# A change to a kernel

A Trainium2 kernel in raw Bass. Each change is traced through the code before it is run; then its result is given, and at the end why.

## The inputs

From the reference program:

~~~python
D_MODEL = 1024
BATCH = 1
SEQ = 256
DEPTH = 2
CHUNK = 64
Q_BLOCK = 128
N_A_LAYERS = DEPTH // 2
N_B_LAYERS = DEPTH - N_A_LAYERS
CONV_WIDTH = 31
D_FF = 4 * D_MODEL
N_HEADS = 8
QK_NOPE_DIM = 128
QK_ROPE_DIM = 64
QK_HEAD_DIM = QK_NOPE_DIM + QK_ROPE_DIM
V_HEAD_DIM = 128
Q_LORA_RANK = 384
KV_LORA_RANK = 256
ROPE_BASE = 10000.0
RMS_EPS = 1e-6
LN_EPS = 1e-5
HEAD_DIM = 64
ROPE_DIM = HEAD_DIM // 4
ROPE_THETA = 500000.0
N_FOX_HEADS = 8
N_DSA_HEADS = 8
N_MOBA_HEADS = D_MODEL // HEAD_DIM
DSA_KV_RANK = 128
DSA_NOPE_DIM = HEAD_DIM - ROPE_DIM
DSA_V_DIM = HEAD_DIM
N_IDX_HEADS = 4
IDX_DIM = 64
DSA_TOPK_MAX = 256
MOBA_BLOCK = 256
MOBA_TOPB_MAX = 3
D_FF_2 = 2816
CONV_WIDTH_2 = 3
MOBA_Q_CHUNK = 16
EPS = 1e-6
N_EVEN = (DEPTH + 1) // 2
N_ODD = DEPTH // 2
FOX_WIDTH = N_FOX_HEADS * HEAD_DIM
DSA_WIDTH = N_DSA_HEADS * HEAD_DIM
EVEN_IN_DIM = sum(EVEN_SIZES)
ODD_IN_DIM = 3 * N_MOBA_HEADS * HEAD_DIM
_drawn_inputs = setup_inputs
def setup_inputs(seed=0):
    out = dict(first_inputs(seed))
    for name, value in second_inputs(seed + 1).items():
        if name != "x":
            out[name + "_2"] = value
    return out
def setup_inputs(seed=0):
    import zlib
    import numpy as np
    out = dict(_drawn_inputs(seed))
    spreads = {}
    factors = {'conv_b_pw1': 2.865,
     'conv_ln_b': 2.749,
     'mla_q_norm_g': 3.315,
     'attn_norm_2': 8.0,
     'ffn_norm_2': 8.0,
     'final_norm_2': 2.91,
     'b_fox_f_2': 5.232,
     'g_ckv_2': 8.0,
     'w_uk_2': 2.951,
     'conv_b_2': 8.0}
    for name, (base, spread) in spreads.items():
        noise = np.random.default_rng([zlib.crc32(name.encode()), seed]).standard_normal(out[name].shape)
        drawn = base * np.exp(spread * noise) if base else spread * noise
        out[name] = __import__('jax').numpy.asarray(drawn.astype(out[name].dtype))
    for name, factor in factors.items():
        out[name] = (out[name] * factor).astype(out[name].dtype)
    return out
~~~

## The kernel

This version passes the check below. Parts that the changes do not touch are left out, as marked.

~~~python
from contextlib import ExitStack
import numpy as np
import concourse.bass as bass
from concourse import mybir
P = 128
D = 1024
T = 256
DC = D // P
TT = T // P
D_FF = 4096
FC = D_FF // P
D_FF2 = 2816
GC = D_FF2 // P
TAPS = 31
# ... lines 15 to 19 left out
U_RING = 4
# ... lines 21 to 24 left out
NOPE, ROPE = 128, 64
Q_RANK, KV_RANK = 384, 256
MOBA_HEADS = 16
HD = 64
ROPE2 = 16
IDX_HEADS = 4
TOPK = T // 4
CHUNK = 64
UNIT = 4096
HALF = UNIT // 2
SW = 256.0
SX = 4.0
SF = 1.0
INV = 1.0 / (SW * SX)
# ... lines 39 to 43 left out
RING = 4
# ... lines 45 to 79 left out
SPAN = P + T
# ... lines 81 to 85 left out
STREAM = [("pw1", 4), ("pw2", 2), ("ff1_0", 8), ("ff2_0", 8), ("kv", 1), ("dq", 1), ("ukv", 1), ("uq", 2),
# ... lines 87 to 90 left out
for _name, _n in STREAM:
# ... lines 92 to 94 left out
USED = {2 * FIRST["kv"] + 1: 3 * D - HALF, 2 * FIRST["dq"] + 1: 3 * D - HALF, 2 * FIRST["uq"]: 5 * Q_RANK,
        2 * FIRST["uq"] + 1: 5 * Q_RANK, 2 * FIRST["uq"] + 2: 2 * Q_RANK, 2 * FIRST["uq"] + 3: 1,
        2 * FIRST["even"] + 10: D, 2 * FIRST["even"] + 11: 1}
QUARTER = HALF // 4
SPREAD = {"mla": (1, 2 * FIRST["uq"] + 5, 2)}
def spread(kind, step, last):
# ... lines 101 to 108 stand in the diff
           ("b_cv_1", GC), ("b_fox", HEADS), ("w_uk2", 4 * P), ("w_uv2", HEADS * HD)]
VCOL = {}
VCOLS = 0
for _name, _n in VECTORS:
    VCOL[_name] = VCOLS
    VCOLS += _n
CONSTANTS = [("copies", CPART * PACK), ("ones", P), ("ident", P), ("rms_eps", 1), ("input_eps", 1), ("ln_eps", 1), ("mla_mask", SPAN),
             ("causal", SPAN), ("swap", P), ("swap2", P), ("cos", T), ("sin", T), ("upto", TT * T), ("pick", HEADS), ("freq2", 1), ("sign2", 1),
             ("keep", 1), ("key_rows", 2), ("query_rows", 2)]
CCOL = {}
CCOLS = 0
for _name, _n in CONSTANTS:
    CCOL[_name] = CCOLS
# ... lines 122 to 126 left out
NORM_AT = {}
NORM_CHUNKS = dict(NORMS)
for _i, (_name, _n) in enumerate(NORMS):
    NORM_AT[_name] = _i
def _starts(names):
    at, found = 0, {}
    for name in names:
# ... lines 134 to 143 stand in the diff
ADDED_AT = {_name: (DC - 1) * _i for _i, _name in enumerate(ADDED)}
BY_TOKEN = ("mix_pre_0", "layer_norm", "mix_post_0", "ffn_post_0", "mix_post_1", "ffn_post_1", "attn_0",
            "g_ckv", "attn_1", "final")
SUM_BANK = {"layer_norm": 4, "attn_0": 4}
COLUMN = {"g_ckv": 4}
SPLIT_AT = _starts(["mix_pre_0", "layer_norm", "ffn_pre_0", "mix_pre_1", "kv_norm", "q_norm", "ffn_pre_1", "attn_0",
                    "ffn2_0", "attn_1", "ffn2_1"])
def constants():
# ... lines 152 to 166 left out
    half = ROPE // 2
# ... lines 168 to 197 left out
def conformer_mla_fox_dsa_moba_kernel(nc, w_stream, vec_dram, const_dram, x_dram, pos_dram, out_dram):
    with ExitStack() as ctx:
        def sb(name, shape, dt=F32):
            return ctx.enter_context(nc.sbuf_tensor(name, shape, dt))
        def sem(name):
            return ctx.enter_context(nc.semaphore(name))
        staged = sb("staged", [P, 2, UNIT])
        w_hi = sb("w_hi", [P, 2, UNIT], F16)
        w_lo = sb("w_lo", [P, 2, UNIT], F16)
        vec = sb("vec", [P, VCOLS])
        cst = sb("cst", [P, CCOLS])
        h = sb("h", [P, DC, T])
        m = sb("m", [P, DC, T])
        sq = sb("sq", [P, DC, T])
        xn = sb("xn", [P, DC, T])
        x_hi = sb("x_hi", [P, DC, T], F16)
        x_lo = sb("x_lo", [P, DC, T], F16)
# ... lines 215 to 220 left out
        tmp = sb("tmp", [P, 4, T])
# ... lines 222 to 224 left out
        posi = sb("posi", [P, T], I32)
        scores = sb("scores", [P, 2, SPAN])
        probs = sb("probs", [P, 3, SPAN])
# ... lines 228 to 233 left out
        unused = sb("unused", [P, 1])
# ... lines 235 to 238 left out
        decay_k = sb("decay_k", [P, T])
# ... lines 240 to 243 left out
        LATE_SCALE = stat[:, 2, :]
# ... lines 245 to 249 left out
        glu_parts = probs[:].rearrange("p b n -> p (b n)").bitcast(F16).rearrange("p (b h t) -> p b h t", b=U_RING, h=2)
# ... lines 251 to 258 left out
        early = [[b.rearrange("p c t -> p (c t)") for b in parts]
                 for parts in ((x_hi[:], x_lo[:]), (f_hi[:, DC:2 * DC], f_hi[:, 2 * DC:3 * DC]))]
        EARLY = {2 * FIRST[f"up_{layer}"] + e: early[e] for layer in range(2) for e in range(2)}
        ps = ctx.enter_context(nc.psum_tensor("ps", [P, 8, 512], F32))
        STAT = ps[:, 7, 0:T]
        SPREAD_SCALE = ps[:, 6, 0:T]
        def v(name, i=0, n=1):
            return vec[:, VCOL[name] + i:VCOL[name] + i + n]
# ... lines 267 to 277 stand in the diff
        squared = sem("squared")
        m_squared = sem("m_squared")
# ... lines 280 to 286 stand in the diff
        u_lo_ready = sem("u_lo_ready")
        u_shifted = [sem(f"u_shifted_{b}") for b in range(U_RING)]
# ... lines 289 to 291 left out
        inverted = sem("inverted")
# ... lines 293 to 297 left out
        late_ready = sem("late_ready")
# ... lines 299 to 301 left out
        x_hi_ready = sem("x_hi_ready")
        x_lo_ready = sem("x_lo_ready")
        act_step = sem("act_step")
        dve_step = sem("dve_step")
        h_ready = {n: sem(f"h_ready_{n}") for n in ("mix_0", "ffn_0", "mix_1", "ffn_1", "oute", "down_0",
                                                   "outo", "down_1")}
        product = {n: sem(f"{n}_product") for n, _ in STREAM}
        drained = {n: sem(f"{n}_drained") for n, _ in STREAM if n not in h_ready}
        u_product = [sem(f"u_{i}_product") for i in range(2)]
        u_drained = [sem(f"u_{i}_drained") for i in range(2)]
        for n in ("oute", "outo", "down_0", "down_1"):
            drained[n] = h_ready[n]
# ... lines 314 to 319 stand in the diff
        ln_squared = sem("ln_squared")
        ln_rooted = sem("ln_rooted")
# ... lines 322 to 327 left out
        g_silu = [sem(f"g_silu_{i}") for i in range(2)]
        p_hi_ready = [sem(f"p_hi_ready_{i}") for i in range(2)]
# ... lines 330 to 336 stand in the diff
        m_scaled = sem("m_scaled")
        forget_sum = sem("forget_sum")
# ... lines 339 to 369 left out
        KINDS = {
            "mla": dict(heads=HEADS, latent=HEADS, terms=mla_terms, mask=lambda hd: k("mla_mask"), pair=False,
                        scale=float(NOPE + ROPE) ** -0.5, v=lambda hd, t: val[:, t, P * hd:P * hd + P]),
# ... lines 373 to 396 left out
        def even_place(n):
            return {0: (qT, 8), 1: (qT, 9), 2: (qT, 10), 3: (qT, 11), 4: (kT, 4), 5: (qT, 0), 6: (kT, 0), 7: (qT, 1),
                    8: (kT, 1), 9: (qT, 2), 12: (kT, 2), 13: (qT, 4), 14: (qT, 5), 15: (qT, 6), 18: (qT, 7), 19: (qT, 3),
# ... lines 400 to 426 stand in the diff
                    sp.dma_start(staged[:, u % 2:u % 2 + 1, 0:columns],
                                 w_stream[bass.ds(i * 2 + u, 1), :, 0:columns].rearrange("u p n -> p u n")).then_inc(
                        landed[u % 2], 16)
                with sp.Fori(0, (end - first) // 2) as i:
# ... lines 431 to 434 left out
            def write_glu(c):
                sp.wait_ge(u_lo_ready, c + 1)
                sp.dma_start(u_rows[c], glu_parts[:, c % U_RING, :, :].rearrange("p h t -> p (h t)")).then_inc(
                    u_written[c % 2], 16)
            def spread_glu(c):
                sp.wait_ge(u_written[c % 2], 16 * (c // 2 + 1))
                if c >= U_RING:
                    sp.wait_ge(conv_product, c - U_RING + 1)
                by_group = u_rows[c].rearrange("(r c) n -> c r n", r=PACK)
                for j in range(PACK):
                    sp.dma_start(shifted[c % U_RING].rearrange("p r h t -> p r (h t)")[CPART * j:CPART * j + CPART, :,
                                                                                       0:U_ROW - PACK],
                                 by_group[:, :, j:j + U_ROW - PACK]).then_inc(u_shifted[c % U_RING], 16)
            def early_unit(u):
                sp.wait_ge(lo_split, 2 * u - 2)
                sp.dma_start(staged[:, u % 2, :], w_stream[u]).then_inc(landed[u % 2], 16)
# ... lines 451 to 453 left out
            for c in range(DC):
                if c in (1, 3):
                    early_unit(4 + c // 2)
                if c + 1 < DC:
                    write_glu(c + 1)
# ... lines 459 to 464 stand in the diff
                stream(at, down, UNIT)
                at = down + dict(STREAM)[f"down_{layer}"]
                stream(down, at, D_FF2)
            for c in range(DC):
                sp.wait_ge(out_written, c + 1)
                sp.dma_start(out_dram[:, c, :], xn[:, c, :]).then_inc(stored, 16)
            sp.wait_ge(stored, 16 * DC)
        @block.tensor
        def _(pe):
            def weights(s, o, n):
                return w_hi[:, s, o:o + n], w_lo[:, s, o:o + n]
            def features(out, s, o, kc, xh, xl, fresh=None, home=None):
                for c in range(kc):
                    if fresh:
                        fresh(c)
                    at = slice(o + P * c, o + P * c + P)
                    wh, wl = (home[0][:, at], home[1][:, at]) if home else weights(s, o + P * c, P)
                    pe.matmul(out, wh, xh[:, c, :], start=(c == 0), stop=False)
                    pe.matmul(out, wh, xl[:, c, :], start=False, stop=False)
                    last = pe.matmul(out, wl, xh[:, c, :], start=False, stop=(c == kc - 1))
                return last
# ... lines 486 to 494 left out
            def together(name, n, xh, xl, fresh):
                arrived(2 * FIRST[name] + (n - 1) // 2)
                for c in range(DC):
                    fresh(c)
                    part(name, FIRST[name] % 2, 0, n, DC, xh, xl, c)
# ... lines 500 to 515 left out
            def normed(name):
                def fresh(c):
                    pe.wait_ge(x_lo_ready, SPLIT_AT[name] + c + 1)
                return fresh
# ... lines 520 to 523 left out
            def spread_scale(name, ready, value):
                pe.wait_ge(ready, value)
                o = COLUMN.get(name, 0) + TT
                for t in range(TT):
                    last = pe.matmul(ps[:, 6, P * t:P * t + P], root_col[:, o + t:o + t + 1].to_broadcast([P, P]), k("ident"),
                                     start=True, stop=True)
                last.then_inc(scale_spread, 1)
            def sums(name):
                i = NORM_AT[name]
                n = NORM_CHUNKS[name]
                if i:
                    pe.wait_ge(rooted, i)
                if name in LATE_ADDED:
                    pe.wait_ge(pool_added, (DC - 1) * (LATE_ADDED.index(name) + 1))
                    if name in BY_TOKEN:
                        by_token(6, stat[:, 4, :], True, True).then_inc(summed, 1)
                        return
                    pe.matmul(STAT, k("ones"), stat[:, 4, :], start=True, stop=True).then_inc(summed, 1)
                    return
                if name in ADDED_AT:
                    pe.wait_ge(m_added, ADDED_AT[name] + n - 1)
                    by_token(6, stat[:, 3, :], True, False)
                    if name in POSTS:
                        pe.wait_ge(last_squared, POSTS.index(name) + 1)
                    else:
                        pe.wait_ge(m_squared, ADDED_AT[name] + n)
                    by_token(6, sq[:, 1, :], False, True).then_inc(summed, 1)
                    return
                for c in range(n):
                    pe.wait_ge(squared, SQUARE_AT[name] + c + 1)
                    if name in BY_TOKEN:
                        last = by_token(6, sq[:, c, :], c == 0, c == n - 1)
                    else:
                        last = pe.matmul(STAT, k("ones"), sq[:, c, :], start=(c == 0), stop=(c == n - 1))
                last.then_inc(summed, 1)
# ... lines 559 to 579 left out
            def keep_warm(n, b=5):
                for _ in range(n):
                    pe.matmul(ps[:, b, 0:T], decay_k[:, 0:P], decay_k[:], start=True, stop=True)
# ... lines 583 to 603 left out
            def attention(kind, start=0, stop=None, behind=None):
# ... lines 605 to 608 left out
                for i in range(start, length(kind) + BEHIND_LAG[kind] if behind else stop or length(kind)):
# ... lines 610 to 632 left out
                    if 0 <= hd < H:
# ... lines 634 to 636 left out
                            pe.wait_ge(s["o_lo"], z + c - 1)
                        o = ps[:, (7, 3)[c % 2], 0:T]
# ... lines 639 to 664 stand in the diff
                for q in range(PACKS):
                    at = slice(PACK * q, PACK * q + T)
# ... lines 667 to 671 left out
            def mean(c):
                pe.wait_ge(conv_ready, c + 1)
# ... lines 674 to 680 stand in the diff
            for c in range(DC - CONV_LAG, DC):
                conv_chunk(c)
# ... lines 683 to 878 left out
            def even_slot(n):
                up_at, scores_at, turn_at, out_at, latent_at = (1, 3, 5, 3, 5) if n < EVEN_ITEMS else (2, 1, 3, 2, 1)
                def fresh(c):
# ... lines 882 to 887 left out
                    if n == 5 and c == 2:
                        pe.wait_ge(drained["even"], 4)
                        for t in range(TT):
                            last = pe.transpose(ps[:, 3, 32 * t:32 * t + 32], gate_rows[:, P * t:P * t + P],
                                                cst[32:64, CCOL["ident"] + 32:CCOL["ident"] + 64])
                        last.then_inc(gates_turned, 1)
                    if n in (5, 6) and c == 5:
                        pe.wait_ge(turned, ROPE_AT["even"] + 3)
# ... lines 896 to 902 stand in the diff
                    if n == 8 and c == 4:
                        pe.wait_ge(scaled, SCALE_AT["g_ckv"] + 1)
# ... lines 905 to 1055 left out
            for n in range(ODD_ITEMS):
                group, r, half = odd_item(n)
# ... lines 1058 to 1066 left out
                last.then_inc(product["odd"], 1)
# ... lines 1068 to 1082 left out
            sums("final")
            spread_scale("final", inverted, NORM_AT["final"] + 1)
        @block.scalar
# ... lines 1086 to 1097 stand in the diff
                    act.activation(EARLY[g][0], staged[:, g // 2 % 2, o:o + HALF], ACT.Copy, scale=SW).then_inc(hi_split, 1)
                elif g < HALVES:
                    hi(g, g // 2 % 2, 16 * (g // 4 + (g > 0)), USED.get(g, HALF))
            def quarter(g, q):
                o = HALF * (g % 2) + QUARTER * q
                act.wait_ge(landed[g // 2 % 2], 16 * (g // 4 + 1))
                ins = act.activation(w_hi[:, g // 2 % 2, o:o + QUARTER], staged[:, g // 2 % 2, o:o + QUARTER], ACT.Copy,
                                     scale=SW)
                if q == 3:
                    ins.then_inc(hi_split, 1)
            def squares(name, src, ready):
                for c in range(NORM_CHUNKS[name]):
                    ready(c)
                    act.activation(sq[:, c, :], src[:, c, :], ACT.Square).then_inc(squared, 1)
            def root(name):
                late = name in LATE
                act.wait_ge(summed, NORM_AT[name] + 1)
# ... lines 1115 to 1119 left out
                act.activation(dst, src, ACT.Sqrt, bias=k("input_eps" if late else "rms_eps"),
                               scale=(INV ** -2 if late else 1.0) / (P * NORM_CHUNKS[name])).then_inc(rooted, 1)
# ... lines 1122 to 1125 left out
            def begin(name, dst, ready, i, c, ahead=0):
                act.wait_ge(ready, i * 2 + (c + 1 + ahead))
                at = bass.ds(i * 2 + c, 1)
                act.activation(dst[:, at, :], h[:, at, :], ACT.Copy,
                               scale=vec[:, bass.ds(i * 2 + (VCOL["kv_in" if name == "mix_pre_1" else name] + c), 1)]
# ... lines 1131 to 1134 left out
            def root_next():
                act.activation(unused[:], k("rms_eps"), ACT.Sqrt)
            def his(name, dst, first=0, end=None):
                base = SCALE_AT[name]
                for c in range(first, end or NORM_CHUNKS[name]):
                    act.wait_ge(scaled, base + c + 1)
                    act.activation(dst[:, c, :], xn[:, c, :], ACT.Copy, scale=SX).then_inc(x_hi_ready, 1)
# ... lines 1142 to 1156 left out
            def attention(kind, start=0, stop=None):
                spec, s, z = KINDS[kind], A[kind], EARLIER[kind]
                H, latent = spec["heads"], spec["latent"]
                for i in range(start, stop or length(kind)):
# ... lines 1161 to 1171 left out
                    if 0 <= hd < H:
# ... lines 1173 to 1175 left out
                        act.activation(probsT[:, hd % 2, :], ps[:, (6, 2)[hd % 2], 0:SPAN], ACT.Copy).then_inc(
                            s["probsT"], 1)
                    for c, b, hd in ended(kind, i):
                        act.wait_ge(s["out"], z + hd + 1)
# ... lines 1180 to 1211 stand in the diff
                    conv_out(j - CONV_LAG - 1)
            for c in range(DC - CONV_LAG - 1, DC):
                conv_out(c)
            for c in range(DC):
                act.wait_ge(ln_centred, c + 1)
                act.activation(sq[:, c, :], conv[:, c, :], ACT.Square).then_inc(ln_squared, 1)
            act.wait_ge(ln_summed, 2)
            act.activation(root_col[:, 0:TT], ps[:, 4:4 + TT, 0], ACT.Sqrt, bias=k("ln_eps"), scale=1.0 / D).then_inc(ln_rooted, 1)
            for c in range(DC + 1):
                if c < DC:
                    act.wait_ge(ln_scaled, c + 1)
                    act.activation(xn[:, c, :], xn[:, c, :], ACT.Silu, bias=v("ln_b", c), scale=v("ln_g", c)).then_inc(
                        act_step, 1)
                if c:
                    act.wait_ge(act_step, c)
                    act.activation(x_hi[:, c - 1, :], xn[:, c - 1, :], ACT.Copy, scale=SX).then_inc(x_hi_ready, 1)
# ... lines 1228 to 1231 left out
            def mlp(layer):
# ... lines 1233 to 1237 left out
                def hidden_chunk(i, n):
                    r = tmp[:, n % 2:n % 2 + 1, :]
                    if n % 2 == 1:
                        act.wait_ge(product[one], i * 8 + (n + 1))
# ... lines 1242 to 1245 left out
                    act.activation(tmp[:, 2 + n % 2:3 + n % 2, :], r, ACT.Square)
                    act.activation(f_hi[:, bass.ds(i * 8 + n, 1), :], r, ACT.Square, scale=SF ** 0.5).then_inc(
                        f_hi_ready[layer], 1)
                for n in range(8):
                    hidden_chunk(0, n)
                with act.Fori(1, dict(STREAM)[one] // 2) as i:
# ... lines 1252 to 1258 stand in the diff
                def unit(i, s):
                    act.wait_ge(product[two], i * 2 + (s + 1))
# ... lines 1261 to 1269 left out
            def last_halves(name, e):
                u = FIRST[name] + dict(STREAM)[name] - 1
                act.wait_ge(product[name], dict(STREAM)[name])
# ... lines 1273 to 1277 left out
            for c in range(DC):
                act.activation(x_hi[:, c, :], h[:, c, :], ACT.Copy, scale=v("mix_pre_1", c)).then_inc(q_in_hi, 1)
# ... lines 1280 to 1306 left out
            for n in range(8, 12):
                half, t = (n - 8) // 2, (n - 8) % 2
# ... lines 1309 to 1346 left out
            def weighted(i):
# ... lines 1348 to 1350 left out
                act.activation(scores[:, i % 2, :], ps[:, 4 + i % 2, 0:SPAN], ACT.Relu,
                               scale=float(HD) ** -0.5 * float(IDX_HEADS) ** -0.5).then_inc(dots_relu, 1)
# ... lines 1353 to 1426 left out
            def glu_mlp(layer, last_stage):
# ... lines 1428 to 1433 left out
                def pair(i, n, parts=(True, True)):
# ... lines 1435 to 1447 left out
                    if old:
                        act.wait_ge(u_drained[layer], i * 4 + n)
                        act.activation(f_hi[:, bass.ds(i * 4 + (n - 1), 1), :], tmp[:, 3 - j:4 - j, :], ACT.Copy,
                                       scale=SF).then_inc(p_hi_ready[layer], 1)
# ... lines 1452 to 1482 left out
            def odd_evac(n):
# ... lines 1484 to 1491 left out
                act.activation(val[:, r - 4, T * group:T * group + T], ps[:, n % 2, 0:T], ACT.Copy,
                               scale=root_col[:, TT + r - 4:TT + r - 3]).then_inc(drained["odd"], 1)
# ... lines 1494 to 1536 left out
        def _(pool):
            def add_squares(name):
                base, at = (DC - 1) * LATE_ADDED.index(name), SQUARE_AT[name]
                for c in range(1, DC):
                    pool.wait_ge(squared, at + c + 1)
                    if c > 1:
                        pool.wait_ge(pool_added, base + c - 1)
                    pool.tensor_tensor(stat[:, 4, :], sq[:, 0, :] if c == 1 else stat[:, 4, :], sq[:, c, :],
                                       ALU.add).then_inc(pool_added, 1)
            def scale_gates(layer):
                pool.wait_ge(inverted, NORM_AT[f"ffn2_{layer}"] + 1)
                with pool.Fori(0, GC // 2) as i:
                    for j in range(2):
                        pool.wait_ge(g_silu[layer], i * 2 + (j + 1))
                        pool.tensor_tensor(tmp[:, j, :], tmp[:, j, :], LATE_SCALE, ALU.mult).then_inc(g_normed[layer], 1)
            def divide(kind, first, end):
                s, z = A[kind], EARLIER[kind]
                for hd in range(first, end):
                    pool.wait_ge(s["inv"], z + hd + 1)
                    for t in range(TT):
                        sl = slice(P * t, P * t + P * (t + 1))
# ... lines 1558 to 1564 stand in the diff
                pool.wait_ge(drained["even"], n + 1)
                pool.tensor_tensor(b[:, c, :], b[:, c, :], LATE_SCALE, ALU.mult).then_inc(normed_rows, 1)
            def decays(c):
                pool.wait_ge(fox_cum_ready, 2)
# ... lines 1569 to 1575 stand in the diff
            late_rows(8)
            late_rows(9)
# ... lines 1578 to 1595 left out
        def _(dve):
            steps = [0]
            def step(ins):
                steps[0] += 1
                ins.then_inc(dve_step, 1)
                return steps[0]
            def chain(ins):
                dve.wait_ge(dve_step, step(ins))
# ... lines 1604 to 1608 left out
            def split(g):
                if g in EARLY:
                    o = HALF * (g % 2)
                    dve.wait_ge(hi_split, g + 1)
                    dve.scalar_tensor_tensor(EARLY[g][1], staged[:, g // 2 % 2, o:o + HALF], SW, EARLY[g][0], ALU.mult,
                                             ALU.subtract).then_inc(lo_split, 1)
                elif g < HALVES:
                    lo(g // 2 % 2, g % 2, g + 1, USED.get(g, HALF))
# ... lines 1617 to 1623 left out
            def low(name, c, dst):
                dve.wait_ge(x_hi_ready, SPLIT_AT[name] + c + 1)
                dve.scalar_tensor_tensor(dst[1][:, c, :], h[:, c, :], v("kv_in" if name == "mix_pre_1" else name, c),
                                         dst[0][:, c, :], ALU.mult, ALU.subtract).then_inc(x_lo_ready, 1)
            def query_low(c):
                dve.wait_ge(q_in_hi, c + 1)
                dve.scalar_tensor_tensor(x_lo[:, c, :], h[:, c, :], v("mix_pre_1", c), x_hi[:, c, :], ALU.mult,
                                         ALU.subtract).then_inc(q_in_lo, 1)
# ... lines 1632 to 1635 left out
            def scale_there(name):
                if name in BY_TOKEN:
                    dve.wait_ge(scale_spread, BY_TOKEN.index(name) + 1)
                    return SPREAD_SCALE
                dve.wait_ge(inverted, NORM_AT[name] + 1)
                return stat[:, 1, :]
            def scale(name, src, gain, dst, lag=1, meanwhile=None):
                n = NORM_CHUNKS[name]
                r = scale_there(name)
                for c in range(n + lag):
                    if c == lag and meanwhile:
                        meanwhile()
                    if c < n:
                        dve.scalar_tensor_tensor(xn[:, c, :], src[:, c, :], v(gain, c), r, ALU.mult,
                                                 ALU.mult).then_inc(scaled, 1)
                    if c >= lag:
                        x_lows(name, c - lag, dst)
# ... lines 1653 to 1722 left out
            def quarter(g, q):
# ... lines 1724 to 1726 left out
                ins = dve.scalar_tensor_tensor(w_lo[at], staged[at], SW, w_hi[at], ALU.mult, ALU.subtract)
                if q == 3:
                    ins.then_inc(lo_split, 1)
            def attention(kind):
                spec, s, z = KINDS[kind], A[kind], EARLIER[kind]
                H = spec["heads"]
                for i in range(length(kind)):
# ... lines 1734 to 1752 left out
                    for c, b, hd in ended(kind, i):
                        dve.wait_ge(s["o_hi"], z + c + 1)
                        dve.scalar_tensor_tensor(x_lo[:, c, :], ps[:, b, 0:T], SX, x_hi[:, c, :], ALU.mult,
                                                 ALU.subtract).then_inc(s["o_lo"], 1)
                    for g, q in spread(kind, i - 4, i == length(kind) - 1):
                        quarter(g, q)
            def angles():
# ... lines 1760 to 1764 left out
                dve.wait_ge(late_loaded, 32)
                chain(dve.tensor_copy(sq[:, 0, :], posi[:]))
                chain(dve.tensor_scalar(sq[:, 1, :], sq[:, 0, :], k("freq2"), None, ALU.mult))
                chain(dve.tensor_scalar(sq[:, 2, :], sq[:, 1, :], float(1.0 / (2 * np.pi)), whole, ALU.mult, ALU.add))
                chain(dve.tensor_scalar(sq[:, 3, :], sq[:, 2, :], whole, None, ALU.subtract))
# ... lines 1770 to 1799 stand in the diff
                    dve.tensor_tensor(packed[:, c, :, :, :], w.unsqueeze(2).to_broadcast([P, PACKS, CPART, PACK]),
# ... lines 1801 to 1815 stand in the diff
            dve.wait_ge(ln_summed, 1)
            dve.wait_ge(conv_ready, DC)
            for c in range(DC):
                dve.scalar_tensor_tensor(conv[:, c, :], STAT, -1.0 / D, conv[:, c, :], ALU.mult, ALU.add).then_inc(
# ... lines 1820 to 1831 left out
            dve.wait_ge(tables_made, 1)
# ... lines 1833 to 2020 left out
                    dve.scalar_tensor_tensor(kT[:, 5, :], kT[:, 4, :], v("g_ckv"), r, ALU.mult, ALU.mult).then_inc(scaled, 1)
# ... lines 2022 to 2107 left out
                        dve.scalar_tensor_tensor(x_lo[:, at, :], hc, vec[:, bass.ds(i * 2 + (VCOL["attn_1"] + s), 1)],
                                                 x_hi[:, at, :], ALU.mult, ALU.subtract).then_inc(x_lo_ready, 1)
# ... lines 2110 to 2178 left out
    def fill(name, chunks, per_unit, first=0):
# ... lines 2180 to 2276 left out
~~~

## The check

Each version is built for the chip and then run in the instruction-level simulator with its race detector on. The run must end, and the outputs must be finite and agree with the reference within bounds. A version can fail by a data race, a semaphore race, a deadlock, NaN or inf, wrong values, a read of memory that it has not written, or a refusal by the build. The simulator fills memory that was never written with NaN and refuses most reads of bytes that still belong to an earlier tile. The race detector takes semaphore waits and drains, with what follows from them, as order. Queue order serves between TensorE's matmuls and transposes, except in the row-tile case below; on another engine it does not order a compute instruction's write after an earlier compute instruction's read, whatever the distance. It also counts as data races, when nothing orders them, two engines on one PSUM bank and 32-partition quadrant, reads included; two matmuls from different row tiles of one tiling mode into one bank and quadrant; and two Pool instructions in which different Q7 cores both read or both write the same 16 partitions, the cores being counted from each operand's start partition. A wait on an engine's compute instruction covers its earlier compute instructions. Most reads of SBUF or PSUM bytes last written under another tensor's name are refused, padding included.

## Change 1, to the kernel above

~~~diff
--- before.py
+++ after.py
@@ -101,8 +101,8 @@
     first, g, halves = SPREAD[kind]
     n = step - first
     return [(g + q // 4, q % 4) for q in range(max(n, 0), 4 * halves if last else min(n + 1, 4 * halves))]
-SCALED_GAINS = ("ffn_pre_0", "mix_pre_1", "kv_in", "ffn_pre_1", "attn_0", "ffn2_0", "attn_1", "ffn2_1")
-VECTORS = [*((_name, DC) for _name in SCALED_GAINS), ("mix_pre_0", DC), ("mix_post_0", DC), ("mix_post_1", DC),
+SCALED_GAINS = ("mix_pre_0", "ffn_pre_0", "mix_pre_1", "kv_in", "ffn_pre_1", "attn_0", "ffn2_0", "attn_1", "ffn2_1")
+VECTORS = [*((_name, DC) for _name in SCALED_GAINS), ("mix_post_0", DC), ("mix_post_1", DC),
            ("ffn_post_0", DC), ("ffn_post_1", DC), ("b_dw", DC), ("b_pw1", 2 * DC),
            ("ln_g", DC), ("ln_b", DC), ("b_pw2", DC), ("q_norm", Q_RANK // P), ("kv_norm", KV_RANK // P),
            ("final", DC), ("g_ckv", 1), ("taps", PACKS * PACK * DC), ("taps2_0", TAPS2 * GC), ("taps2_1", TAPS2 * GC), ("b_cv_0", GC),
@@ -134,10 +134,10 @@
         found[name] = at
         at += NORM_CHUNKS.get(name, DC)
     return found
-LATE = ("ffn_pre_0", "mix_pre_1", "ffn_pre_1", "attn_0", "ffn2_0", "attn_1", "ffn2_1")
-LATE_ADDED = ("ffn2_0", "attn_1", "ffn2_1")
+LATE = ("mix_pre_0", "ffn_pre_0", "mix_pre_1", "ffn_pre_1", "attn_0", "ffn2_0", "attn_1", "ffn2_1")
+LATE_ADDED = ("mix_pre_0", "ffn2_0", "attn_1", "ffn2_1")
 POSTS = ("mix_post_0", "ffn_post_0", "mix_post_1", "ffn_post_1")
-SCALE_AT = _starts(["mix_pre_0", "kv_norm", "q_norm", "g_ckv"])
+SCALE_AT = _starts(["kv_norm", "q_norm", "g_ckv"])
 SQUARE_AT = _starts(["mix_pre_0", "ffn_pre_0", "mix_pre_1", "kv_norm", "q_norm", "ffn_pre_1", "attn_0", "g_ckv", "ffn2_0",
                      "attn_1", "ffn2_1"])
 ADDED = (*POSTS, "final")
@@ -267,11 +267,11 @@
         def k(name, n=None):
             n = n or dict(CONSTANTS)[name]
             return cst[:, CCOL[name]:CCOL[name] + n]
-        cst_loaded = sem("cst_loaded")
-        vec_loaded = sem("vec_loaded")
-        taps_loaded = sem("taps_loaded")
+        early_loaded = sem("early_loaded")
         late_loaded = sem("late_loaded")
-        landed_early = sem("landed_early")
+        landed_early = [sem(f"landed_early_{i}") for i in range(2)]
+        early_hi = sem("early_hi")
+        early_lo = sem("early_lo")
         landed = [sem("landed_0"), sem("landed_1")]
         hi_split = sem("hi_split")
         lo_split = sem("lo_split")
@@ -280,7 +280,7 @@
         m_added = sem("m_added")
         last_squared = sem("last_squared")
         scale_spread = sem("scale_spread")
-        x_loaded = sem("x_loaded")
+        x_loaded = [sem(f"x_loaded_{i}") for i in range(2)]
         tables_made = sem("tables_made")
         pack_built = sem("pack_built")
         u_hi_ready = sem("u_hi_ready")
@@ -314,6 +314,7 @@
         out_written = sem("out_written")
         stored = sem("stored")
         glu = sem("glu")
+        gate_ready = sem("gate_ready")
         conv_ready = sem("conv_ready")
         ln_summed = sem("ln_summed")
         ln_centred = sem("ln_centred")
@@ -330,7 +331,6 @@
         p_lo_ready = [sem(f"p_lo_ready_{i}") for i in range(2)]
         swapped = sem("swapped")
         turned = sem("turned")
-        tables = sem("tables")
         sines = sem("sines")
         ckv_turned = sem("ckv_turned")
         ckv_rows = sem("ckv_rows")
@@ -400,27 +400,35 @@
                     20: (kT, 3)}.get(n)
         def even_bank(n):
             return n if n < 3 else (n - 3) % 2
+        def glu_bank(j):
+            return 2 * j if j < 3 else 2 * ((j - 3) % 2)
+        def glu_freed(j):
+            return {3: 1, 4: 2}.get(j, j - 1) if j >= 3 else 0
         def wait_from(engine, semaphore, value):
             if not isinstance(value, int) or value > 0:
                 engine.wait_ge(semaphore, value)
         block = ctx.enter_context(nc.Block())
         @block.sync
         def _(sp):
-            sp.dma_start(h[:], x_dram).then_inc(x_loaded, 16)
-            early = CCOL["mla_mask"]
-            sp.dma_start(cst[:, 0:early], const_dram[:, 0:early]).then_inc(cst_loaded, 16)
-            gains = VCOL["taps"]
-            sp.dma_start(vec[:, 0:gains], vec_dram[:, 0:gains]).then_inc(vec_loaded, 16)
-            def load(u, s):
-                sp.dma_start(staged[:, s:s + 1, :], w_stream[bass.ds(u, 1)].rearrange("u p n -> p u n")).then_inc(
-                    landed[s], 16)
-            for e in range(2):
-                half = slice(HALF * e, HALF * e + HALF)
-                sp.dma_start(staged[:, 0, half], w_stream[0, :, half]).then_inc((landed_early, landed[0])[e], 16)
-            load(1, 1)
-            sp.dma_start(vec[:, gains:], vec_dram[:, gains:]).then_inc(taps_loaded, 16)
-            sp.dma_start(cst[:, early:], const_dram[:, early:]).then_inc(late_loaded, 16)
-            sp.dma_start(posi[:], pos_dram).then_inc(late_loaded, 16)
+            gains, early = VCOL["taps"], CCOL["mla_mask"]
+            def first_output(q):
+                at = slice(D * q, D * q + D)
+                sp.dma_start(staged[:, 0, at], w_stream[0, :, at]).then_inc(landed_early[q % 2] if q < 3 else landed[0], 16)
+            sp.dma_start(vec[:, 0:gains], vec_dram[:, 0:gains]).then_inc(early_loaded, 16)
+            first_output(0)
+            for q in range(2):
+                sp.dma_start(h[:, 4 * q:4 * q + 4, :], x_dram[:, 4 * q:4 * q + 4, :]).then_inc(x_loaded[q], 16)
+            first_output(1)
+            sp.wait_ge(early_loaded, 16)
+            sp.dma_start(cst[:, 0:early], const_dram[:, 0:early]).then_inc(early_loaded, 16)
+            sp.wait_ge(landed_early[0], 16)
+            first_output(2)
+            first_output(3)
+            sp.wait_ge(landed_early[1], 16)
+            sp.dma_start(staged[:, 1, 0:HALF], w_stream[1, :, 0:HALF]).then_inc(landed_early[1], 16)
+            sp.dma_start(staged[:, 1, HALF:], w_stream[1, :, HALF:]).then_inc(landed[1], 16)
+            sp.wait_ge(early_loaded, 32)
+            sp.dma_start(vec[:, gains:], vec_dram[:, gains:]).then_inc(early_loaded, 16)
             def stream(first, end, columns):
                 def unit(i, u):
                     sp.wait_ge(lo_split, i * 4 + (2 * u - 2))
@@ -459,6 +467,8 @@
                 spread_glu(c)
             early_unit(6)
             early_unit(7)
+            sp.dma_start(cst[:, early:], const_dram[:, early:]).then_inc(late_loaded, 16)
+            sp.dma_start(posi[:], pos_dram).then_inc(late_loaded, 16)
             at = 8
             for layer in range(2):
                 down = FIRST[f"down_{layer}"]
@@ -639,26 +649,32 @@
                         pT = probsT[:, hd % 2, :]
                         pe.matmul(o, spec["v"](hd, 0), pT[:, 0:T], start=True, stop=False)
                         pe.matmul(o[:, P:T], spec["v"](hd, 1), pT[:, T:SPAN], start=False, stop=True).then_inc(s["out"], 1)
-            pe.wait_ge(dve_step, 2)
-            keep_warm(7)
-            pe.wait_ge(cst_loaded, 16)
-            sums("mix_pre_0")
-            spread_scale("mix_pre_0", inverted, NORM_AT["mix_pre_0"] + 1)
-            keep_warm(4)
-            together("pw1", 2, x_hi, x_lo, normed("mix_pre_0"))
+            pe.wait_ge(dve_step, 1)
+            keep_warm(9, 7)
             def glu_chunk(j):
                 u, s = FIRST["pw1"] + j // 2, (FIRST["pw1"] + j // 2) % 2
+                def norm_sums(c):
+                    if c == 1:
+                        pe.wait_ge(early_loaded, 32)
+                        sums("mix_pre_0")
+                    if c == 6:
+                        spread_scale("mix_pre_0", inverted, NORM_AT["mix_pre_0"] + 1)
                 for e in range(2):
                     n = 2 * j + e
-                    if e == 0:
+                    if j < 2 and e == 0:
+                        pe.wait_ge(early_lo, j + 1)
+                    elif e == 0 or j < 2:
                         arrived(2 * u + j % 2)
-                    if j >= 2:
-                        pe.wait_ge((drained["pw1"], glu)[e], j - 1)
-                    features(ps[:, n % RING, 0:T], s, n % 4 * DC * P, DC, x_hi, x_lo).then_inc(product["pw1"], 1)
+                    if j >= 3:
+                        pe.wait_ge(drained["pw1"], 2 * glu_freed(j) - 1 + e)
+                    features(ps[:, glu_bank(j) + e, 0:T], s, n % 4 * DC * P, DC, x_hi, x_lo,
+                             normed("mix_pre_0") if n == 0 else norm_sums if n == 3 else None).then_inc(product["pw1"], 1)
             def conv_chunk(c):
                 b = 4 + c % 3
                 pe.wait_ge(u_shifted[c % U_RING], SHIFTED * (c // U_RING + 1))
                 pe.wait_ge(pack_built, 2 * c + 2)
+                if c == 0:
+                    pe.wait_ge(drained["pw1"], 6)
                 if c >= 3:
                     pe.wait_ge(conv_ready, c - 2)
                 u = shifted[c % U_RING]
@@ -674,7 +690,7 @@
                 last = pe.matmul(STAT, k("ones"), conv[:, c, :], start=(c == 0), stop=(c == DC - 1))
                 if c == DC - 1:
                     last.then_inc(ln_summed, 1)
-            for j in range(1, DC):
+            for j in range(DC):
                 glu_chunk(j)
                 if j >= CONV_LAG:
                     conv_chunk(j - CONV_LAG)
@@ -896,7 +912,7 @@
                         dot(2 * n - 10)
                         dot(2 * n - 9)
                     if n == 6 and c == 1:
-                        pe.wait_ge(late_ready, 1)
+                        pe.wait_ge(late_ready, 2)
                         sums("g_ckv")
                     if n == 7 and c == 1:
                         spread_scale("g_ckv", inverted, NORM_AT["g_ckv"] + 1)
@@ -1086,12 +1102,12 @@
         def _(act):
             def hi(g, s, at, n=HALF):
                 o = HALF * (g % 2)
-                if g:
+                if g != 2:
                     act.wait_ge(landed[s], at)
                 act.activation(w_hi[:, s, o:o + n], staged[:, s, o:o + n], ACT.Copy, scale=SW).then_inc(hi_split, 1)
             def split(g):
-                if g == 0:
-                    act.wait_ge(landed_early, 16)
+                if g == 2:
+                    act.wait_ge(landed_early[1], 32)
                 if g in EARLY:
                     o = HALF * (g % 2)
                     act.wait_ge(landed[g // 2 % 2], 16 * (g // 4 + 1))
@@ -1180,32 +1196,46 @@
                         act.activation(x_hi[:, c, :], ps[:, b, 0:T], ACT.Copy, scale=SX).then_inc(s["o_hi"], 1)
                     for g, q in spread(kind, i, False):
                         quarter(g, q)
-            act.wait_ge(x_loaded, 16)
-            squares("mix_pre_0", h, lambda c: None)
+            def first_output(q):
+                act.wait_ge(landed_early[q % 2] if q < 3 else landed[0], 32 if q == 2 else 16)
+                at = slice(D * q, D * q + D)
+                act.activation(w_hi[:, 0, at], staged[:, 0, at], ACT.Copy, scale=SW).then_inc((early_hi, hi_split)[q % 2], 1)
+            def first_squares(chunks):
+                for c in chunks:
+                    act.activation(sq[:, c, :], h[:, c, :], ACT.Square).then_inc(squared, 1)
+            act.wait_ge(dve_step, 1)
+            act.activation(unused[:], decay_k[:, 0:1], ACT.Sqrt)
+            first_output(0)
+            act.wait_ge(tables_made, 1)
+            for c in range(DC):
+                act.wait_ge(x_loaded[c // 4], 16)
+                act.activation(x_hi[:, c, :], h[:, c, :], ACT.Copy, scale=v("mix_pre_0", c)).then_inc(x_hi_ready, 1)
+            first_output(1)
+            first_squares(range(4))
+            first_output(2)
+            first_output(3)
+            first_squares(range(4, DC))
+            split(2)
             root("mix_pre_0")
-            split(0)
-            his("mix_pre_0", x_hi, 0, 3)
-            split(1)
-            his("mix_pre_0", x_hi, 3, DC)
-            for g in range(2, 4):
-                split(g)
+            act.activation(unused[:], k("rms_eps"), ACT.Sigmoid)
+            split(3)
             def conv_out(c):
                 act.wait_ge(conv_product, c + 1)
                 act.activation(conv[:, c, :], ps[:, 4 + c % 3, 0:T], ACT.Identity, bias=v("b_dw", c)).then_inc(
                     conv_ready, 1)
             u0 = FIRST["pw1"]
-            act.wait_ge(tables_made, 1)
+            act.wait_ge(tables_made, 2)
             for j in range(DC):
-                act.wait_ge(product["pw1"], 2 * j + 1)
+                act.wait_ge(drained["pw1"], 2 * j + 1)
                 if j >= 2:
                     act.wait_ge(glu, j - 1)
-                act.activation(m[:, 2 * (j % 2), :], ps[:, 2 * j % RING, 0:T], ACT.Sigmoid, bias=v("b_pw1", DC + j),
-                               scale=INV).then_inc(drained["pw1"], 1)
+                act.activation(m[:, 2 * (j % 2), :], tmp[:, j % 2, :], ACT.Sigmoid, bias=v("b_pw1", DC + j)).then_inc(
+                    gate_ready, 1)
                 act.wait_ge(glu, j + 1)
                 if j >= U_RING:
                     act.wait_ge(u_shifted[j - U_RING], SHIFTED)
                 act.activation(glu_parts[:, j % U_RING, 0, TAPS - 1:TAPS - 1 + T], m[:, 2 * (j % 2) + 1, :], ACT.Copy,
-                               scale=INV * SX).then_inc(u_hi_ready, 1)
+                               scale=SX).then_inc(u_hi_ready, 1)
                 act.wait_ge(product["pw1"], 2 * j + 2)
                 split(2 * u0 + j + 4)
                 if j >= CONV_LAG + 1:
@@ -1252,7 +1282,7 @@
                     for n in range(8):
                         hidden_chunk(i, n)
                 if layer == 0:
-                    act.wait_ge(tables, 1)
+                    act.wait_ge(tables_made, 6)
                     act.activation(tmp[:, 2, :], tmp[:, 0, :], ACT.Sin).then_inc(sines, 1)
                     act.activation(tmp[:, 3, :], tmp[:, 0, :], ACT.Sin, scale=0.5).then_inc(sines, 1)
                 u0, units = FIRST[two], dict(STREAM)[two]
@@ -1558,7 +1588,7 @@
                         last = pool.tensor_tensor(probs[:, hd % 3, sl], probs[:, hd % 3, sl],
                                                   peak[:, hd % 2, 6 + t:7 + t].to_broadcast([P, P * (t + 1)]), ALU.mult)
                     last.then_inc(s["norm"], 1)
-            pool.wait_ge(late_loaded, 32)
+            add_squares("mix_pre_0")
             divide("mla", 0, HEADS)
             def late_rows(n):
                 b, c = even_place(n)
@@ -1569,7 +1599,7 @@
                 for hd in (2 * c, 2 * c + 1):
                     pool.tensor_tensor(decay_q[:, hd, :], decay_base, cst[:, CCOL["pick"] + hd:CCOL["pick"] + hd + 1].to_broadcast(
                         [P, T]), ALU.mult).then_inc(decay_rows, 1)
-            pool.wait_ge(late_ready, 1)
+            pool.wait_ge(late_ready, 2)
             for n in (4, 5, 6, 7):
                 late_rows(n)
             decays(0)
@@ -1770,30 +1800,49 @@
                 chain(dve.scalar_tensor_tensor(sq[:, 1, :], sq[:, 3, :], -turn1, sq[:, 1, :], ALU.mult, ALU.add))
                 chain(dve.scalar_tensor_tensor(sq[:, 1, :], sq[:, 3, :], -turn2, sq[:, 1, :], ALU.mult, ALU.add))
                 chain(dve.scalar_tensor_tensor(sq[:, 1, :], sq[:, 3, :], -turn3, sq[:, 1, :], ALU.mult, ALU.add))
-                dve.tensor_scalar(tmp[:, 0, :], sq[:, 1, :], 3.1415925, -3.1415925, ALU.min, ALU.max).then_inc(tables, 1)
+                dve.tensor_scalar(tmp[:, 0, :], sq[:, 1, :], 3.1415925, -3.1415925, ALU.min, ALU.max).then_inc(tables_made, 1)
                 dve.wait_ge(sines, 2)
                 step(dve.tensor_scalar(sin2[:], tmp[:, 2, :], k("sign2"), None, ALU.mult))
                 chain(dve.tensor_tensor(cos2[:], tmp[:, 3, :], tmp[:, 3, :], ALU.mult))
                 chain(dve.tensor_scalar(cos2[:], cos2[:], -2.0, 1.0, ALU.mult, ALU.add))
+            step(dve.memset(decay_k[:], 0.0))
             dve.memset(pad[:], 0.0)
             dve.memset(logf_rows[:], 0.0)
-            chain(dve.memset(decay_k[:], 0.0))
-            step(dve.memset(probs[:], 0.0))
+            dve.wait_ge(early_loaded, 16)
+            at = slice(VCOL[SCALED_GAINS[0]], VCOL[SCALED_GAINS[-1]] + DC)
+            dve.tensor_scalar(vec[:, at], vec[:, at], SX, None, ALU.mult).then_inc(tables_made, 1)
+            dve.memset(probs[:], 0.0)
+            def first_output(q):
+                dve.wait_ge((early_hi, hi_split)[q % 2], q // 2 + 1)
+                at = slice(D * q, D * q + D)
+                dve.scalar_tensor_tensor(w_lo[:, 0, at], staged[:, 0, at], SW, w_hi[:, 0, at], ALU.mult,
+                                         ALU.subtract).then_inc((early_lo, lo_split)[q % 2], 1)
+            first_output(0)
+            dve.wait_ge(tables_made, 1)
+            for c in range(DC):
+                low("mix_pre_0", c, (x_hi, x_lo))
+            first_output(1)
+            first_output(2)
+            first_output(3)
+            at = slice(VCOL["b_dw"], VCOL["b_dw"] + DC)
+            dve.tensor_scalar(vec[:, at], vec[:, at], 1.0 / INV, None, ALU.mult).then_inc(tables_made, 1)
+            split(2)
+            split(3)
             invert("mix_pre_0")
-            dve.wait_ge(vec_loaded, 16)
-            scale("mix_pre_0", h, "mix_pre_0", (x_hi, x_lo), 3, lambda: split(0))
-            split(1)
-            at = slice(VCOL[SCALED_GAINS[0]], VCOL[SCALED_GAINS[-1]] + DC)
-            dve.tensor_scalar(vec[:, at], vec[:, at], SX, None, ALU.mult)
-            at = slice(VCOL["b_dw"], VCOL["b_pw1"] + DC)
-            dve.tensor_scalar(vec[:, at], vec[:, at], 1.0 / INV, None, ALU.mult).then_inc(tables_made, 1)
-            dve.wait_ge(taps_loaded, 16)
+            dve.tensor_copy(LATE_SCALE, scale_there("mix_pre_0")).then_inc(late_ready, 1)
+            def late_pair(j):
+                dve.wait_ge(product["pw1"], 2 * j + 1)
+                dve.tensor_tensor(tmp[:, j % 2, :], ps[:, glu_bank(j), 0:T], LATE_SCALE, ALU.mult).then_inc(drained["pw1"], 1)
+                dve.wait_ge(product["pw1"], 2 * j + 2)
+                dve.tensor_tensor(tmp[:, 2 + j % 2, :], ps[:, glu_bank(j) + 1, 0:T], LATE_SCALE, ALU.mult).then_inc(
+                    drained["pw1"], 1)
+            dve.wait_ge(late_ready, 1)
+            late_pair(0)
+            dve.wait_ge(early_loaded, 48)
             dve.tensor_copy(copies16, k("copies")).then_inc(tables_made, 1)
             dve.tensor_scalar(taps_hi, v("taps", 0, TAP_COLS), SW, None, ALU.mult).then_inc(tables_made, 1)
-            dve.wait_ge(tables_made, 3)
+            dve.wait_ge(tables_made, 4)
             dve.scalar_tensor_tensor(taps_lo, v("taps", 0, TAP_COLS), SW, taps_hi, ALU.mult, ALU.subtract).then_inc(tables_made, 1)
-            split(2)
-            split(3)
             def pack(c):
                 for taps, packed in ((taps_hi, pack_hi), (taps_lo, pack_lo)):
                     w = taps[:, PACKS * PACK * c:PACKS * PACK * (c + 1)].rearrange("p (q r) -> p q r", q=PACKS)
@@ -1801,15 +1850,17 @@
                                       copies16.rearrange("p (m r) -> p m r", r=PACK).unsqueeze(1).to_broadcast(
                                           [P, PACKS, CPART, PACK]), ALU.mult).then_inc(pack_built, 1)
             u0 = FIRST["pw1"]
-            dve.wait_ge(tables_made, 4)
+            dve.wait_ge(tables_made, 5)
             for j in range(DC):
-                dve.wait_ge(drained["pw1"], j + 1)
-                dve.wait_ge(product["pw1"], 2 * j + 2)
-                dve.scalar_tensor_tensor(m[:, 2 * (j % 2) + 1, :], ps[:, (2 * j + 1) % RING, 0:T], v("b_pw1", j),
+                if j:
+                    late_pair(j)
+                dve.wait_ge(drained["pw1"], 2 * j + 2)
+                dve.wait_ge(gate_ready, j + 1)
+                dve.scalar_tensor_tensor(m[:, 2 * (j % 2) + 1, :], tmp[:, 2 + j % 2, :], v("b_pw1", j),
                                          m[:, 2 * (j % 2), :], ALU.add, ALU.mult).then_inc(glu, 1)
                 dve.wait_ge(u_hi_ready, j + 1)
                 dve.scalar_tensor_tensor(glu_parts[:, j % U_RING, 1, TAPS - 1:TAPS - 1 + T], m[:, 2 * (j % 2) + 1, :],
-                                         INV * SX, glu_parts[:, j % U_RING, 0, TAPS - 1:TAPS - 1 + T], ALU.mult,
+                                         SX, glu_parts[:, j % U_RING, 0, TAPS - 1:TAPS - 1 + T], ALU.mult,
                                          ALU.subtract).then_inc(u_lo_ready, 1)
                 split(2 * u0 + j + 4)
                 pack(j)
~~~

### Trace

1. Hunks in order.
 - `SCALED_GAINS` and `VECTORS`: `mix_pre_0` moves to the front of the scaled gains. `LATE`, `LATE_ADDED` and `SCALE_AT` follow.
 - Semaphores: `early_loaded`, `landed_early[2]`, `early_hi`, `early_lo`, `x_loaded[2]` and `gate_ready` are new. `cst_loaded`, `vec_loaded`, `taps_loaded` and `tables` go.
 - `glu_bank` and `glu_freed`: PSUM banks 0 to 5 for pw1.
 - Sync: unit 0 in four quarters, `h` in two halves, unit 1 in two halves; the late constants load after `early_unit(7)`.
 - PE: warm-up in bank 7, norm sums inside group n=3, conv waits on `drained["pw1"]` 6, g_ckv waits `late_ready` 2.
 - Act: quarter splits, unnormalised `x_hi`, gate read from `tmp`, sines behind `tables_made` 6.
 - Pool: `add_squares("mix_pre_0")` replaces the `late_loaded` wait.
 - DVE: quarter lows, `LATE_SCALE`, `late_pair`, `tables_made` renumbered.

2. DMA semaphores. `early_loaded` reaches 16 (gains), 32 (constants) and 48 (taps), with `sp.wait_ge(early_loaded, 16)` and `32` between issues. `landed_early[0]` gets q=0, a wait for 16, then q=2 for 32. `landed_early[1]` gets q=1, a wait for 16, then unit 1's first half for 32. `landed[0]` gets q=3 and `landed[1]` gets unit 1's second half. On these semaphores no two transfers in flight share a count, which is what the Trainium skill's DMA page warns of. The `late_loaded` pair is awaited only at the full 32.

3. Does the split numbering still fit? Act q=0,2 raise `early_hi` to 1,2 and q=1,3 raise `hi_split` to 1,2. `split(2)` waits `landed_early[1]` 32 and gives 3; `split(3)` waits `landed[1]` 16*(0+1)=16 and gives 4. The DVE mirrors this into `lo_split`. g=4 waits `landed[0]` 32, unit 2's count. SP's `lo_split` 2 before refilling slot 0 follows q=3, hence all four quarters. Consistent.

4. PE weights. n=0 waits `early_lo` 1 (columns 0:1024), n=1 `arrived(0)`, n=2 `early_lo` 2, n=3 `arrived(1)`, n=4 `arrived(2)`. The body of `arrived` is not printed; its use elsewhere fits `lo_split` >= g+1. `split(4)` on act overwrites columns 0:2048 after `product["pw1"]` 2, both readers done.

5. Who writes the operands of `x_hi`? DVE scales the gains after `early_loaded` 16 and gives `tables_made` 1. Act waits for it and for `x_loaded[c // 4]`. `low` reads `h` after `x_hi_ready`, which follows act's load wait, and DVE itself waits `tables_made` 1. `x_lo_ready` counts 8, so later `SPLIT_AT` values hold. `scaled` loses 8 increments and `SCALE_AT` loses the same 8.

6. Norm chain, tested for a cycle. Act makes eight squares before `root`. Pool adds: c=1 waits `squared` 2, c=7 waits 8, `pool_added` reaches 7. PE at n=3, c=1 waits `early_loaded` 32 and `pool_added` 7*(0+1), then sums in banks 6 and 7. Act `root` needs only `summed` 1, then `split(3)`. DVE takes lows 2 and 3, then `invert`. PE at c=6 spreads after `inverted`; DVE copies `LATE_SCALE` after `scale_spread` 1. No edge leads back. The open group n=3 is in bank 3; the sums' start flags touch banks 6 and 7 only, and the Trainium skill's PSUM page confines such a clear to its bank. The inner lines of `root` and `invert` are left out; attn_1 already is late, by token and pool-added.

7. Units. The late root carries INV^-2, so `LATE_SCALE` is INV/rms. Products are scaled SW*SX, so `tmp` holds true values. Sigmoid drops `scale=INV`, the value bias is unscaled because the `1/INV` range now covers only `b_dw`, and the u parts use SX in place of INV*SX. The conv product is SW*SX times the value and `b_dw` is multiplied by 1/INV, which matches.

8. Banks. j=0,1,2 take pairs 0-1, 2-3, 4-5. j=3 reuses 0-1 and waits drained 1,2; j=4 takes 2-3, waits 3,4; j=5 takes 0-1 last used by j=3, waits 7,8; j=6 waits 9,10 for j=4; j=7 waits 11,12 for j=5. Each is `late_pair` of the previous user. conv 0 writes bank 4 after drained 6, so pair 4-5 is read out; conv 2 uses bank 6, whose last reader, the `LATE_SCALE` copy, precedes drained 1. Bank 7 holds the warm-up, the norm sums of the second token tile, which act's `root` reads, and then `mean`, which waits for act's `conv_ready`.

9. Could drained 6 before conv 0 hang? `late_pair(2)` needs products 5,6 and DVE's trips 0,1. `CONV_LAG` is not printed; at 2 or more, chunk 2 is issued first. A lag of 1 would hang, but nothing printed shows that. DVE trip 1 needs products 3,4 and, of act, trip 1 only: `gate_ready` 2, `u_hi_ready` 2, then `hi_split` 6. Trip 7: PE needs drained 12 from `late_pair(5)`, act needs `u_shifted[3]`, which chunk 3 supplies.

10. `tmp` reuse. `late_pair(j+2)` rewrites `tmp[:, j%2]` after DVE waited `gate_ready` j+1, and `tmp[:, 2+j%2]` after `u_hi_ready` j+1, which act posts after `glu` j+1. The multiply waits drained 2j+2 for both halves. `m[:, 2*(j%2)+1]` is rewritten two trips later; `u_hi_ready` of the trip between follows a DVE `glu` instruction issued after the u_lo read, so that read is covered.

11. `tables_made` runs gains 1, b_dw 2, copies 3, taps_hi 4, taps_lo 5, angles 6. DVE waits 4 before taps_lo and 5 before packing; act waits 2 for b_dw and 6 for the sines. All increments are on DVE.

12. Removed waits. The un-semaphored `probs` memset is covered by `glu` 1 before act writes `glu_parts`. `dve_step` 1 now marks `decay_k`, which PE and act read after it; later counts come from `steps[0]`. Pool lost `late_loaded`, but its first late constant comes after `fox_cum_ready`, behind DVE's own wait in `angles`. SP reaches the late load once `lo_split` is 12, given by trip 7 without any late constant. Unprinted literal waits on `dve_step`, `late_ready` or `drained["pw1"]` cannot be judged.

13. Operands: `late_pair` has one PSUM input, and the pool adds only SBUF. Semaphores grow by 2 net (six go, eight come); the total is not printed.

14. Forecast: no fault follows from the printed lines. The riskiest new access is conv chunk 0 writing bank 4 over pw1's third pair, closed by `pe.wait_ge(drained["pw1"], 6)`. Residual risk lies in unprinted waits and the semaphore total. The version is expected to pass.

Verdict before the run: it passes the check (chance of passing: 80 in 100).

### Result

The version passed the check. It also gave the right result on a Trainium2 chip.

## Why change 1 passed

A near version read memory that it had not written, or went out of bounds:

~~~text
RuntimeError: Attempt to read data for sbuf tensor cst (id: 10) accessed memory that's uninitialized
~~~

From that version to this one:

~~~diff
--- before.py
+++ after.py
@@ -1204,5 +1204,6 @@
                 for c in chunks:
                     act.activation(sq[:, c, :], h[:, c, :], ACT.Square).then_inc(squared, 1)
-            root_next()
+            act.wait_ge(dve_step, 1)
+            act.activation(unused[:], decay_k[:, 0:1], ACT.Sqrt)
             first_output(0)
             act.wait_ge(tables_made, 1)
~~~

The first Sqrt on the scalar engine, issued early and written into `unused`, could most easily have broken. The near version called `root_next()`, whose body is `act.activation(unused[:], k("rms_eps"), ACT.Sqrt)`, with no wait ahead of it in the lines shown. `k("rms_eps")` is a slice of `cst`, which the sync engine now loads only after `sp.wait_ge(early_loaded, 16)`, once the gains have landed. Nothing held the read back, so the simulator refused it: "sbuf tensor cst ... accessed memory that's uninitialized". The message names the tensor; that `root_next()` is the reader follows from its being the replaced line.

This version reads `decay_k[:, 0:1]` after `act.wait_ge(dve_step, 1)`. The first `dve_step` increment printed outside the body of `angles()`, which itself waits for `late_loaded`, is `step(dve.memset(decay_k[:], 0.0))`, so those bytes exist and hold zero, whose root is finite.

The later reads of early constants on that engine are held too. `root("mix_pre_0")` waits for `summed`, which the tensor engine posts only after `pe.wait_ge(early_loaded, 32)`. The Sigmoid over `k("rms_eps")` follows that root in program order.

The deciding rule, no read before the bytes are written, comes from the check and the message.

The trace in hindsight. Step 12 decided it, in the sentence "`dve_step` 1 now marks `decay_k`, which PE and act read after it". It did not ask what an early read of `cst` would meet, and step 14 ranked conv chunk 0 in bank 4 as riskier. That access is held by `pe.wait_ge(drained["pw1"], 6)`.

Steps 4 and 6 rested on left-out bodies (`arrived`, parts of `root` and `invert`), step 9 on an unprinted `CONV_LAG`, and step 12 on a Pool order not printed in full. The pass settles for this version the lag doubt, the unprinted literal waits and the semaphore total.

To carry over. When a change delays or splits the load of a constants tensor, check every early read of it, including a dummy activation whose result is unused, for a wait that follows that load.
